# A change to a kernel

A Trainium2 kernel in raw Bass. Each change is traced through the code before it is run; then its result is given, and at the end why.

## The inputs

From the reference program:

~~~python
D_MODEL = 1024
BATCH = 1
SEQ = 1024
DEPTH = 1
DEC_BATCH = 8
DEC_SEQ = 8
PAST_LEN = 256
PAGE_SIZE = 128
HEAD_DIM = 64
N_HEADS = D_MODEL // HEAD_DIM
H_A = (3 * N_HEADS) // 8
G_B = N_HEADS // 4
H_C = N_HEADS - H_A - G_B
W_A = H_A * HEAD_DIM
W_B = G_B * HEAD_DIM
W_C = H_C * HEAD_DIM
MIX_WIDTH = W_A + W_B + W_C
GDN_CONV = 4
GDN_CHUNK = 64
CHUNK = 128
FOX_QBLOCK = 128
D_FF = 2816
FFN_CONV = 3
N_IN = 4 * W_A + 2 * H_A + 2 * W_B + 3 * W_C + H_C
EPS = 1e-6
NEG_INF = -1e30
kernel_name = 'hymba_gdn_gmlp_fox_convffn_step'
~~~

The reference program's inputs, by name, type and shape:

~~~text
x_prompt: float32 [1, 1024, 1024]
x_sample: float32 [8, 8, 1024]
state_gdn_conv: float32 [1, 8, 3, 1152]
state_gdn_S: float32 [1, 8, 6, 64, 64]
cache_fox_k: float32 [1, 20, 128, 6, 64]
cache_fox_v: float32 [1, 20, 128, 6, 64]
cache_fox_logf: float32 [1, 20, 128, 6]
state_ffn_conv: float32 [1, 8, 2, 5632]
page_table: int32 [8, 2]
c_prompt: float32 [1, 1024]
c_sample: float32 [8, 1024]
w_ada: float32 [1, 1024, 6144]
b_ada: float32 [1, 6144]
g_pre_mix: float32 [1, 1024]
g_post_mix: float32 [1, 1024]
g_pre_ffn: float32 [1, 1024]
g_post_ffn: float32 [1, 1024]
w_in: float32 [1, 1024, 3218]
w_out: float32 [1, 1024, 1024]
gdn_conv_w: float32 [1, 4, 1152]
gdn_A_log: float32 [1, 6]
gdn_dt_bias: float32 [1, 6]
gdn_norm_g: float32 [1, 64]
chunk_ln_g: float32 [1, 256]
chunk_ln_b: float32 [1, 256]
chunk_w_s: float32 [1, 4, 128, 128]
chunk_b_s: float32 [1, 4, 128]
fox_f_bias: float32 [1, 6]
w_up: float32 [1, 1024, 5632]
ffn_conv_w: float32 [1, 3, 5632]
w_down: float32 [1, 2816, 1024]
~~~

## The kernel

This version passes the check below. Parts that the changes do not touch are left out, as marked.

~~~python
from contextlib import ExitStack
import concourse.bass as bass
import numpy as np
from concourse import mybir
F32 = mybir.dt.float32
BF16 = mybir.dt.bfloat16
F32R = mybir.dt.float32r
I32 = mybir.dt.int32
ACT = mybir.ActivationFunctionType
ALU = mybir.AluOpType
AX = mybir.AxisListType
P = 128
D = 1024
KD = D // P
SEQ = 1024
NT = SEQ // P
NBATCH = 8
SSEQ = 8
NSAMP = NBATCH * SSEQ
TOK = SEQ + NSAMP
HD = 64
H_A, G_B, H_C = 6, 4, 6
# ... lines 23 to 39 left out
COLS = tuple((c, min(THIRD, TOK - c)) for c in range(0, TOK, THIRD))
REST = SEQ - 2 * THIRD
TM_PARTS = ((W_A, 2 * W_B), (0, W_A), (W_A + 2 * W_B, W_C))
# ... lines 43 to 49 left out
C_CAUS = C_ROW48 + H_C * SSEQ
C_BLK = C_CAUS + SSEQ
C_HALF = C_BLK + NBATCH
C_COMB = C_HALF + 2
C_SEL9 = C_COMB + 5 * H_A
C_END = C_SEL9 + NSEQ
D_SEL = 0
D_LVL = D_SEL + 2 * H_A * P
# ... lines 58 to 64 stand in the diff
    i, j = np.arange(P)[:, None], np.arange(P)[None, :]
    c[:, C_ID:C_ID + P] = i == j
    c[:, C_TRI:C_TRI + P] = j >= i
    c[:, C_TRI8:C_TRI8 + NSAMP] = ((j >= i) & (j // SSEQ == i // SSEQ))[:, :NSAMP]
    for q in range(4):
        for h in range(H_A):
            o = C_PAIR + (h // 2) * P + (h % 2) * HD
            c[32 * q + h, o:o + HD] = 1
# ... lines 73 to 88 left out
R_BETA, R_LNQ, R_LNK, R_LNB, R_GC, R_ND, R_REST = 0, H_A, 2 * H_A, 3 * H_A, 32, 64, 96
COMBINED = (((R_BETA, 1.0),),
            ((R_GC, -1.0), (R_LNK, -0.5)),
            ((R_GC, 1.0), (R_LNB, 1.0), (R_LNK, -0.5)),
            ((R_GC, 1.0), (R_LNQ, -0.5)),
            ((R_REST, 1.0), (R_LNK, -0.5)))
def delta_constants():
    c = np.zeros((P, D_END), np.float32)
# ... lines 97 to 105 stand in the diff
    c[:, D_BD:D_BD + P] = i // 16 == j // 16
    c[:, D_MASK:D_MASK + P] = np.where(j >= i, 0.0, NEG)
    c[:, D_MASK + P:D_MASK + 2 * P] = np.where(j > i, 0.0, NEG)
    i, j = i[:NSAMP], j[:, :NSAMP]
    same = i // SSEQ == j // SSEQ
    c[:NSAMP, D_MASK8:D_MASK8 + NSAMP] = np.where((j >= i) & same, 0.0, NEG)
    c[:NSAMP, D_MASK8 + NSAMP:D_MASK8 + 2 * NSAMP] = np.where((j > i) & same, 0.0, NEG)
    return c
def reset_rows():
    r = np.ones((2 * H_A, TOK), np.float32)
# ... lines 116 to 120 left out
    def __init__(self, eng, sem, base=0):
        self.eng, self.sem, self.base, self.n = eng, sem, base, 0
    def link(self, ins, K=None):
# ... lines 124 to 132 left out
    for sem, n in waits:
        eng.wait_ge(sem, n)
def after(eng, sem, n):
    if not (isinstance(n, int) and n <= 0):
        eng.wait_ge(sem, n)
# ... lines 138 to 143 left out
    def sem(name, ahead=0):
        taken.append(nc.alloc_semaphore(name=name))
        if ahead:
            nc.sync.sem_inc(taken[-1], ahead)
        return taken[-1]
    return sem
def flat(ap):
    return ap.rearrange("p a n -> p (a n)")
# ... lines 152 to 171 left out
def token_projection(nc, ctx, K):
    with ExitStack() as own:
        sem = stage_semaphores(nc, own)
        sb = lambda n, s, d=F32: own.enter_context(nc.sbuf_tensor(n, s, d))
# ... lines 176 to 222 left out
        ln_chain, ln_var, ln_v, ln_r, vln_set, mix_mm, ob_chain, ob_set, gate_set, half_set, ws_set, cv_out = (
            sem("tp_" + n) for n in "ln_chain ln_var ln_v ln_r vln_set mix_mm ob_chain ob_set gate_set half_set ws_set cv_out".split())
# ... lines 225 to 230 left out
        def _(sp):
# ... lines 232 to 239 left out
            def raw_load(r):
                s, i = r // 4, r % 4
                c0, n = TM_PARTS[s]
# ... lines 243 to 245 left out
                sp.dma_start(raw[:, r % 2, :, 0:n], K.w_tm_d[:, 2 * i:2 * i + 2, c0:c0 + n]).then_inc(raw_in[r % 2], 16)
# ... lines 247 to 305 left out
        def _(pool):
# ... lines 307 to 324 left out
            def lo(t):
                pool.wait_ge(hi_set, t + 1)
                pool.tensor_tensor(K.h_lo[:, :, cols(t)], hs[:, :, 0:ROWS[t]], K.h_hi[:, :, cols(t)], ALU.subtract).then_inc(lo_set, 1)
# ... lines 328 to 333 left out
            def split(r):
                s, i = r // 4, r % 4
                n = TM_PARTS[s][1]
                pool.wait_ge(whi_set, r + 1)
                pool.tensor_tensor(weights(s)[:, 1, 2 * i:2 * i + 2], raw[:, r % 2, :, 0:n], weights(s)[:, 0, 2 * i:2 * i + 2],
                                   ALU.subtract).then_inc(wlo_p, 1)
# ... lines 340 to 356 left out
        def _(pe):
# ... lines 358 to 402 left out
            def mix(t):
                n = ROWS[t]
                if t == 0:
                    pe.wait_ge(ws_set, 2)
                pe.wait_ge(vln_set, t + 1)
                after(pe, ob_set, t)
                for g in range(G_B):
                    w = wsT[:, g, :] if n == P else wsT8[:, g, :]
                    last = pe.matmul(psM[0:n, g * HD:(g + 1) * HD], w, uv[0:n, t % 2, W_B + g * HD:W_B + (g + 1) * HD],
                                     start=True, stop=True)
                last.then_inc(mix_mm, 1)
# ... lines 414 to 423 left out
            for k in range(STEPS):
# ... lines 425 to 427 left out
                if 1 <= k <= NTT:
                    mix(k - 1)
# ... lines 430 to 434 left out
        def _(act):
# ... lines 436 to 438 left out
            def norm(t):
# ... lines 440 to 443 left out
                act.activation(xt[0:n, t % 2], xt[0:n, t % 2], ACT.Copy, scale=ss[0:n, t % 2, 2:3]).then_inc(xn_set, 1)
            def collect(g):
                act.wait_ge(mod_mm, 2 * g + 2)
                after(act, comb_mm, g - 1)
                act.activation(part[:, g % 2], psP[:], ACT.Copy).then_inc(part_set, 1)
            def split(r):
                s, i = r // 4, r % 4
                n = TM_PARTS[s][1]
                act.wait_ge(raw_in[r % 2], 16 * (r // 2 + 1))
                if s == 2:
                    act.wait_ge(z_mm, NTT)
                act.activation(weights(s)[:, 0, 2 * i:2 * i + 2], raw[:, r % 2, :, 0:n], ACT.Copy).then_inc(whi_set, 1)
            def hi(t):
                act.wait_ge(h_set, t + 1)
                act.activation(K.h_hi[:, :, cols(t)], hs[:, :, 0:ROWS[t]], ACT.Copy).then_inc(hi_set, 1)
            def result(k):
# ... lines 460 to 468 left out
                else:
                    after(act, v_out[t % 2], 32 * (t // 2))
                    act.activation(vs[0:n, t % 2], z, ACT.Copy).then_inc(z_out, 1)
# ... lines 472 to 491 left out
        def _(dve):
# ... lines 493 to 502 left out
            def split(r):
                s, i = r // 4, r % 4
                n = TM_PARTS[s][1]
                dve.wait_ge(whi_set, r + 1)
                dve.tensor_tensor(weights(s)[:, 1, 2 * i:2 * i + 2], raw[:, r % 2, :, 0:n], weights(s)[:, 0, 2 * i:2 * i + 2],
                                  ALU.subtract).then_inc(wlo_d, 1)
# ... lines 509 to 534 left out
            def layernorm(t):
# ... lines 536 to 540 left out
                ln.link(dve.tensor_scalar(v, v, mv[0:n, 0:1], mv[0:n, 3:4], ALU.subtract, ALU.mult))
                ln.link(dve.tensor_tensor(v, v, lng[0:n], ALU.mult))
                dve.tensor_tensor(v, v, lnb[0:n], ALU.add).then_inc(vln_set, 1)
            def gated(t):
# ... lines 545 to 548 left out
                dve.wait_ge(mix_mm, t + 1)
# ... lines 550 to 578 left out
def feature_projection(nc, ctx, K):
    with ExitStack() as own:
        sem = stage_semaphores(nc, own)
        sb = lambda n, s, d=F32: own.enter_context(nc.sbuf_tensor(n, s, d))
# ... lines 583 to 588 left out
        yb = sb("fp_y", [P, 3, TOK])
        sq = sb("fp_sq", [P, TOK])
        rb = sb("fp_r", [2, TOK])
        ln = sb("fp_ln", [2 * H_A, TOK])
# ... lines 593 to 598 left out
        reset = sb("fp_reset", [P, TOK])
        rowx = sb("fp_rowx", [P, TOK])
        rowe = sb("fp_rowe", [P, TOK])
        logf = sb("fp_logf", [P, TOK])
        ps = [own.enter_context(nc.psum_tensor(f"fp_ps{i}", [P, 3, 512], F32)) for i in range(2)]
# ... lines 604 to 617 left out
        PIECES = ((0, 512), (512, 512), (SEQ, NSAMP))
# ... lines 619 to 621 left out
        def _(sp):
# ... lines 623 to 628 left out
            sp.dma_start(K.vx[0:NSAMP, NT], K.scr_v[SEQ:TOK]).then_inc(v_in, 16)
# ... lines 630 to 659 left out
        def _(pe):
            def norm(a, p):
                c, w = PIECES[p]
# ... lines 663 to 704 left out
            for j in range(PAIRS):
                w = K.cst[32:32 + H_A, C_PAIR + j * P:C_PAIR + (j + 1) * P]
                pe.matmul(psR[:, 16 * j:16 * j + NT], w, K.rows[32:32 + H_A, P - 1:SEQ:P], start=True, stop=True)
                last = pe.matmul(psR[:, 16 * j + 8:16 * j + 16], w, K.rows[32:32 + H_A, SEQ + SSEQ - 1:TOK:SSEQ],
# ... lines 709 to 711 left out
        def _(pool):
# ... lines 713 to 718 left out
            def split(i):
                pool.wait_ge(w_hi_set, i + 1)
                after(pool, fm_mm, i - 1)
                pool.tensor_tensor(w_lo[:, i % 2], wf[:, i % 2], w_hi[:, i % 2], ALU.subtract).then_inc(w_lo_set, 1)
# ... lines 723 to 735 left out
        def _(act):
            act.wait_ge(zero_set, 3)
            def split(i):
                act.wait_ge(w_in[i % 2], 16 * (i // 2 + 1))
                after(act, fm_mm, i - 1)
                act.activation(w_hi[:, i % 2], wf[:, i % 2], ACT.Copy).then_inc(w_hi_set, 1)
            def thirds(dst, bank):
                return ((dst[:, 0:2 * THIRD].rearrange("p (a n) -> p a n", a=2), bank[:, 0:2, 0:THIRD]),
                        (dst[:, 2 * THIRD:SEQ], bank[:, 2, 0:REST]))
            def evict(i):
# ... lines 746 to 749 left out
                for o, z in thirds(zp[:, k, TAPS_A - 1:], ps[1 - k]):
                    act.activation(o, z, ACT.Copy)
                act.activation(zs[:, k, :, TAPS_A - 1:], ps[1 - k][:, 2, REST:REST + NSAMP].rearrange("p (b s) -> p b s", s=SSEQ),
                               ACT.Copy).then_inc(fm_out, 1)
# ... lines 754 to 769 left out
            act.activation(K.rows[0:32, SEQ:TOK], sample[0:32], ACT.Sigmoid)
            for o, z in thirds(x, ps[0]):
                act.activation(o, z, ACT.Identity, bias=bias[:, 0:1])
            chain.link(act.activation(x[:, SEQ:TOK], sample, ACT.Identity, bias=bias[:, 0:1]))
# ... lines 774 to 786 left out
            for c in range(FT_C):
# ... lines 788 to 793 left out
                for o, z in thirds(K.qkc[:, c], ps[i % 2]):
                    act.activation(o, z, ACT.Copy, scale=scale)
                act.activation(K.qkc[:, c, SEQ:TOK], ps[i % 2][:, 2, REST:REST + NSAMP], ACT.Copy, scale=scale).then_inc(fm_out, 1)
# ... lines 797 to 803 left out
        def _(dve):
            dve.wait_ge(small_in, 80)
            def conv(i):
# ... lines 807 to 809 left out
                ys = yb[:, i % 3, SEQ:TOK].rearrange("p (b s) -> p b s", s=SSEQ)
# ... lines 811 to 827 left out
            def norm(a):
                after(dve, r_out, 16 * a)
                for p, (c, w) in enumerate(PIECES):
# ... lines 831 to 840 left out
            chain.link(dve.scalar_tensor_tensor(logf[64:96], x[64:96], 0.0, e[64:96], ALU.min, ALU.subtract))
            chain.link(dve.scalar_tensor_tensor(logf[0:32], x[0:32], 0.0, e[0:32], ALU.min, ALU.subtract))
# ... lines 843 to 849 left out
            dve.tensor_tensor(K.rows[96:96 + H_A, 0:SEQ].rearrange("p (t n) -> p t n", n=P),
                              g[:, :, P - 1:P].broadcast_to([H_A, NT, P]), g, ALU.subtract)
            g = K.rows[r, SEQ:TOK].rearrange("p (t n) -> p t n", n=SSEQ)
            chain.link(dve.tensor_tensor(K.rows[96:96 + H_A, SEQ:TOK].rearrange("p (t n) -> p t n", n=SSEQ),
                                         g[:, :, SSEQ - 1:SSEQ].broadcast_to([H_A, NBATCH, SSEQ]), g, ALU.subtract))
# ... lines 855 to 862 left out
def forgetting_attention(nc, ctx, K):
    with ExitStack() as own:
        sem = stage_semaphores(nc, own)
        sb = lambda n, s, d=F32: own.enter_context(nc.sbuf_tensor(n, s, d))
# ... lines 867 to 916 left out
        def spread(eng, n):
# ... lines 918 to 925 left out
            else:
                eng.activation(dst, src, ACT.Copy).then_inc(pt_act, 1)
        def output(eng, q, hh):
# ... lines 929 to 931 left out
            if eng is nc.scalar:
                eng.wait_ge(pv_mm, 2 * q + hh + 1)
                eng.activation(K.h_hi[at], src, ACT.Copy).then_inc(o_act, 1)
            else:
                eng.wait_ge(o_act, 2 * q + hh + 1)
                eng.tensor_tensor(K.h_lo[at], src, K.h_hi[at], ALU.subtract).then_inc(o_dve, 1)
# ... lines 938 to 976 left out
        def _(pe):
# ... lines 978 to 1045 left out
            pe.matmul(psO[1][0:R, 0:NSAMP], K.cst[64:64 + H_C, C_ROW48:C_ROW48 + R], K.rows[64:64 + H_C, SEQ:TOK], start=True, stop=True)\
# ... lines 1047 to 1058 left out
        def _(act):
# ... lines 1060 to 1067 left out
            def spread_c(b):
                act.wait_ge(ca_t, b + 1)
                after(act, ca_v, b)
                for ps, rows in free:
                    act.activation(ptc[rows, 0:NPAGE], ps[rows, 0:NPAGE * R].rearrange("p (c r) -> p c r", c=NPAGE), ACT.Copy)\
                        .then_inc(ca_pt, 1)
                act.activation(ptc[0:SSEQ, NPAGE], psO[1][0:SSEQ, NPAGE * R:(NPAGE + 1) * R], ACT.Copy).then_inc(ca_pt, 1)
# ... lines 1075 to 1091 left out
            for ps, rows in free:
                act.activation(K.h_hi[rows, 5:8, SEQ:TOK], ps[rows, OUT:512].rearrange("p (j t) -> p j t", j=PAIRS), ACT.Copy)\
                    .then_inc(ca_hi, 1)
        @block.vector
        def _(dve):
# ... lines 1097 to 1115 left out
            def decay_c(b):
                dve.wait_ge(page_in[b % 2], LOADS * (b // 2 + 1))
                chain.link(dve.tensor_tensor_scan(dn[:, b % 2, 0:PAST], one, dn[:, b % 2, 0:PAST], 0.0, ALU.mult, ALU.subtract))
# ... lines 1119 to 1156 left out
            for e, (ps, rows) in enumerate(free):
                dve.wait_ge(ca_hi, e + 1)
                dve.tensor_tensor(K.h_lo[rows, 5:8, SEQ:TOK], ps[rows, OUT:512].rearrange("p (j t) -> p j t", j=PAIRS),
                                  K.h_hi[rows, 5:8, SEQ:TOK], ALU.subtract).then_inc(ca_lo, 1)
def delta_rule(nc, ctx, K):
    with ExitStack() as own:
        sem = stage_semaphores(nc, own)
        sb = lambda n, s, d=F32: own.enter_context(nc.sbuf_tensor(n, s, d))
        H, G3, NP, NG = H_A, 3, NT + 1, (NT + 2) // 2
        SEQ_OF = [NT] + list(range(NT))
        SIZE = [NSAMP] + [P] * NT
# ... lines 1168 to 1177 stand in the diff
        bv = sb("dr_bv", [P, NP, H, HD])
        bm = sb("dr_bm", [96, 2, 16, 16])
        bt = sb("dr_bt", [96, NG, 16, 16])
        btT = sb("dr_btT", [96, 2, 16, 16])
        bx = sb("dr_bx", [96, 256])
        td = sb("dr_td", [P, NP, 2, H, 16])
        T = sb("dr_T", [P, 2, H, P])
        TT = sb("dr_TT", [P, 2, H, P])
        X = sb("dr_X", [P, H, P])
        ot = sb("dr_ot", [P, 2, H, P])
        R = sb("dr_R", [P, H, HD])
        oq = sb("dr_oq", [P, H, HD])
        vn = sb("dr_vn", [P, H, HD])
        osb, oo, sq = (stg[:, k, 2 * PAIRS:FT_A, :].rearrange("p w (a d) -> p (w a) d", a=2) for k in range(3))
        tok = sb("dr_tok", [P, 2, W_A + W_B])
        ss = sb("dr_ss", [P, 3, H])
        mhalf = sb("dr_mhalf", [P, H])
        S = sb("dr_S", [P, PAIRS, HD])
        S2 = sb("dr_S2", [P, PAIRS, HD])
        S0 = sb("dr_S0", [P, PAIRS, NBATCH, HD])
        pick = dc[0:NSAMP, D_SEL:D_SEL + 2 * NBATCH * HD].rearrange("p (w b d) -> p w b d", w=2, b=NBATCH)
        kqT = dc[:, D_SEL + 2 * NBATCH * HD:D_SEL + 2 * NBATCH * HD + PAIRS * 2 * NSAMP].rearrange("p (j w t) -> p j w t", j=PAIRS, w=2)
        bank = [own.enter_context(nc.psum_tensor(f"dr_ps{i}", [P, 512], F32)) for i in range(8)]
# ... lines 1201 to 1206 stand in the diff
        (ex_set, ex0_set, x_mm, x_set, y_mm, t_set, tt_set, tt6_set, kq_mm, r_set, r_chain, oq_set, vn_mm, vn_set, s_mm, o_mm,
         s2_set, s_set, osb_set, sq_set, red_set, rn_chain, rn_set, oo_set, og_set, ot_mm, h_set, hh_set) = (
            sem("dr_" + n) for n in ("ex_set ex0_set x_mm x_set y_mm t_set tt_set tt6_set kq_mm r_set r_chain oq_set vn_mm vn_set s_mm "
                                     "o_mm s2_set s_set osb_set sq_set red_set rn_chain rn_set oo_set og_set ot_mm h_set hh_set").split())
        sk_mm, sk_set, pick_set, st_mm, s0_scaled, s0_set, s_out = (
            sem("dr_" + n) for n in "sk_mm sk_set pick_set st_mm s0_scaled s0_set s_out".split())
        g_in, la_out, la_in = ([sem(f"dr_{n}{k}") for k in range(3)] for n in ("g_in", "la_out", "la_in"))
        m_in, tok_in = ([sem(f"dr_{n}{k}") for k in range(2)] for n in ("m_in", "tok_in"))
# ... lines 1215 to 1223 left out
        def substitute(eng, g):
            nb = H * blocks(GROUP[g][0]) * len(GROUP[g])
# ... lines 1226 to 1230 left out
            for r in range(15):
# ... lines 1232 to 1236 left out
                chain.link(eng.tensor_tensor(rest, rest, x, ALU.subtract))
# ... lines 1238 to 1241 left out
        def _(sp):
            sp.dma_start(dc[:], K.dcst_d).then_inc(dc_in, 16)
            def load(i):
                n, c0 = SIZE[i], START[i]
                after(sp, g_mm, 4 * (i - 2))
                sp.dma_start(stg[:, i % 3, :, 0:n], K.scr_qkv[:, :, c0:c0 + n]).then_inc(g_in[i % 3], 16)
# ... lines 1248 to 1252 left out
            def gather(g):
                after(sp, sub_set, g - 1)
                row = 0
                for i in GROUP[g]:
                    sp.wait_ge(la_out[i % 3], 32 * (i // 3 + 1))
                    nb = H * blocks(i)
                    sp.dma_start(bm[row:row + nb, g % 2], K.la_blocks(i, SIZE[i])).then_inc(m_in[g % 2], 16)
                    row += nb
            def solved(g):
                sp.wait_ge(sub_set, g + 1)
                nb = blocks(GROUP[g][0])
                rows, o = H * nb * len(GROUP[g]), 8 * H * GROUP[g][0]
# ... lines 1265 to 1267 left out
            def spread(g):
                sp.wait_ge(t_out[g], 32)
                for i in GROUP[g]:
                    n, nb = SIZE[i], blocks(i)
                    for w in range(2):
                        src = K.scr_T[w, i, 0:H * nb].rearrange("(h b) (r c) -> h b r c", h=H, r=16)
                        sp.dma_start(td[0:n, i, w], src.rearrange("h b r c -> (b r) h c")).then_inc(td_in[g], 16)
            def again(i):
                n, c0 = SIZE[i], START[i]
# ... lines 1277 to 1283 left out
                sp.dma_start(stg[:, i % 3, 0:2 * PAIRS, 0:n], K.scr_qkv[:, 0:2 * PAIRS, c0:c0 + n]).then_inc(g_in[i % 3], 16)
                for a in (1, 0):
                    sp.dma_start(la[0:n, i % 3, :, a, 0:n], K.la_at(i, n, a)).then_inc(la_in[i % 3], 16)
            def gates(i):
                n, c0 = SIZE[i], START[i]
# ... lines 1289 to 1291 left out
                sp.dma_start(tok[0:n, i % 2], K.scr_tok[c0:c0 + n]).then_inc(tok_in[i % 2], 16)
# ... lines 1293 to 1318 left out
            for i in range(4, NP):
                again(i)
                gates(i - 1)
            gates(NP - 1)
            sp.wait_ge(s0_set, PAIRS)
            sp.dma_start(K.s_S, S0[:]).then_inc(s_out, 16)
            sp.wait_ge(s_set, NP)
            sp.dma_start(K.p_S, S[:]).then_inc(s_out, 16)
# ... lines 1327 to 1332 stand in the diff
            pool.wait_ge(bt_init, 1)
            for g in range(NG):
                pool.memset(bt[:, g].rearrange("p r c -> p (r c)")[:, 0:256:17], 1.0).then_inc(bt_init, 1)
            pool.wait_ge(init, 1)
            pool.wait_ge(dc_in, 16)
            def expand(i, w):
                n, nb = SIZE[i], blocks(i)
                dst = (T, TT)[w][0:n, i % 2, :, 0:n].rearrange("p h (b c) -> p h b c", c=16)
                src = td[0:n, i, w].unsqueeze(2).broadcast_to([n, H, nb, 16])
                mask = dc[0:n, D_BD:D_BD + n].rearrange("p (b c) -> p b c", c=16).unsqueeze(1).broadcast_to([n, H, nb, 16])
                pool.wait_ge(td_in[group_of[i]], 32 * len(GROUP[group_of[i]]))
                return pool.tensor_tensor(dst, src, mask, ALU.mult)
            def masked(i, l):
                mask = dc[:, D_LVL + l * P:D_LVL + (l + 1) * P].unsqueeze(1).broadcast_to([P, H, P])
# ... lines 1347 to 1366 left out
            def gate(i):
# ... lines 1368 to 1370 left out
                pool.tensor_tensor(flat(oo[0:n]), flat(oo[0:n]), tok[0:n, i % 2, 0:W_A], ALU.mult).then_inc(og_set, 1)
# ... lines 1372 to 1394 left out
            gate(NP - 1)
        @block.tensor
        def _(pe):
            def turn_kv(i):
                n = SIZE[i]
                pe.wait_ge(g_in[i % 3], 16 * (i // 3 + 1))
                for w, ps in ((1, bank_k), (2, bank_v)):
                    after(pe, kv_out, 2 * (i - 1) + w)
# ... lines 1403 to 1410 stand in the diff
                    ps = Q[e, x]
                    pe.matmul(ps[0:n, 0:2 * nh * n], id16[0:n, 0:n], mask[:, 0:2 * nh, :], start=True, stop=False)
                    for y in range(nh):
# ... lines 1414 to 1421 stand in the diff
                n = SIZE[i]
                seen = set()
                for x, y in ((0, 0), (0, 1), (1, 0)):
                    for e in range(2):
                        h, r = 4 * x + 2 * y + e, half[e]
                        b = 2 * x + e
                        if b not in seen:
                            pe.wait_ge(e_set, exp_count(i, b))
                            seen.add(b)
                        ins = pe.matmul(Q[e, x][0:n, 2 * y * n:2 * (y + 1) * n], stg[r, i % 3, PAIRS + h // 2, 0:n],
                                        stg[r, i % 3, h // 2:2 * PAIRS:PAIRS, 0:n], start=True, stop=True)
# ... lines 1433 to 1438 stand in the diff
                decays(i)
                if i + 1 < NP:
                    turn_kv(i + 1)
                grams(i)
            def x_of(i, l, g):
                p = i - 1
                if l == 0:
                    pe.wait_ge(ex_set, 4 * p + 3)
# ... lines 1447 to 1453 left out
                for x in range(G3):
                    h = 2 * x + g
                    if l < 2:
                        last = pe.matmul(A[g][:, x * P:(x + 1) * P], ot[:, l, h, :], T[:, i % 2, h, :], start=True, stop=True)
                    else:
                        last = pe.matmul(A[g][HD:P, x * HD:(x + 1) * HD], la[0:HD, i % 3, h, 1, HD:P], T[0:HD, i % 2, h, 0:HD],
                                         start=True, stop=True)
                last.then_inc(x_mm, 1)
            def y_of(i, l, g):
# ... lines 1463 to 1468 left out
                if l < 2:
                    for x in range(G3):
                        h = 2 * x + g
                        last = pe.matmul(A[g][:, x * P:(x + 1) * P], TT[:, i % 2, h, :], X[:, h, :], start=True, stop=True)
                    last.then_inc(y_mm, 1)
                for x in range(G3):
                    h = 2 * x + g
                    if l < 2:
                        last = pe.matmul(B[g][:, x * P:(x + 1) * P], X[:, h, :], TT[:, i % 2, h, :], start=True, stop=True)
                    else:
                        last = pe.matmul(B[g][0:HD, x * HD:(x + 1) * HD], X[HD:P, h, 0:HD], TT[HD:P, i % 2, h, HD:P],
# ... lines 1480 to 1495 left out
            def new_values(i):
# ... lines 1497 to 1506 left out
                for h in range(H):
                    last = pe.matmul(ps[0:n, h * HD:(h + 1) * HD], TT[0:n, i % 2, h, 0:n], R[0:n, h, :], start=True, stop=True)
                last.then_inc(vn_mm, 1)
            def outputs(i):
# ... lines 1511 to 1513 left out
                if i:
# ... lines 1515 to 1517 left out
                    for h in range(H):
# ... lines 1519 to 1522 left out
                for h in range(H):
                    last = pe.matmul(ps[0:n, h * HD:(h + 1) * HD], la[0:n, i % 3, h, 0, 0:n], vn[0:n, h, :], start=True, stop=True)
                last.then_inc(o_mm, 1)
            def turn_out(i):
# ... lines 1527 to 1530 left out
                for j in range(PAIRS):
                    pe.transpose(C[0][:, j * n:(j + 1) * n], flat(oo[0:n])[:, j * P:(j + 1) * P], K.ident[0:n, 0:n])
# ... lines 1533 to 1553 left out
            def sample_update():
                n = NSAMP
                pe.wait_ge(oq_set, 1)
                for h in range(H):
                    pe.wait_ge(pick_set, h + 1)
                    last = pe.matmul(C[h // 2][half[h % 2], :], ko[0:n, 0, h, :], flat(pick[:, h % 2]), start=True, stop=True)
# ... lines 1560 to 1591 left out
                    y_of(i + 1, 1, 0)
                turn_out(i - 1)
                if more:
                    y_of(i + 1, 1, 1)
                    x_of(i + 1, 2, 0)
                    x_of(i + 1, 2, 1)
                    y_of(i + 1, 2, 0)
                    y_of(i + 1, 2, 1)
# ... lines 1600 to 1605 stand in the diff
            act.activation(mk16[:, 2:4], dc[:, D_MASK:D_MASK + 2 * P].rearrange("p (a t) -> p a t", a=2), ACT.Copy)
# ... lines 1607 to 1612 stand in the diff
                    act.wait_ge(la_out[i % 3], 32 * (i // 3))
                for b, (e, x, nh) in enumerate(BANK):
                    act.wait_ge(e_mm, 4 * i + b + 1)
                    for y in range(nh):
                        h = 4 * x + 2 * y + e
                        act.activation(la[0:n, i % 3, h, :, 0:n],
                                       Q[e, x][0:n, 2 * y * n:2 * (y + 1) * n].rearrange("p (a t) -> p a t", a=2), ACT.Exp,
                                       bias=K.tm[0:n, t, H + h:H + h + 1]).then_inc(e_set, 1)
            def x_out(i, l, g):
                p = i - 1
                act.wait_ge(x_mm, 6 * p + 2 * l + g + 1)
                if l < 2:
                    ins = act.activation(X[:, g::2, :], A[g][:, 0:G3 * P].rearrange("p (h c) -> p h c", h=G3), ACT.Copy)
                else:
                    ins = act.activation(X[HD:P, g::2, 0:HD], A[g][HD:P, 0:G3 * HD].rearrange("p (h c) -> p h c", h=G3), ACT.Copy)
                ins.then_inc(x_set, 1)
            def tt6(i, g):
                p = i - 1
                act.wait_ge(y_mm, 10 * p + 8 + g + 1)
                act.activation(TT[0:HD, i % 2, g::2, HD:P], B[g][0:HD, 0:G3 * HD].rearrange("p (h c) -> p h c", h=G3), ACT.Copy,
                               scale=-1.0).then_inc(tt6_set, 1)
            def values(i):
# ... lines 1635 to 1637 left out
                if i == 1:
                    act.wait_ge(pick_set, H)
                act.activation(flat(vn[0:n]), (C[2] if i else C[3])[0:n, 0:W_A], ACT.Copy).then_inc(vn_set, 1)
# ... lines 1641 to 1645 left out
            def mixed(i):
                n, c0 = SIZE[i], START[i]
                act.wait_ge(ot_mm, i + 1)
                act.activation(K.h_hi[:, 0:3, c0:c0 + n], C[0][:, 0:3 * n].rearrange("p (j c) -> p j c", j=3), ACT.Copy).then_inc(hh_set, 1)
                act.activation(K.h_hi[:, 3:5, c0:c0 + n], C[1][:, 0:2 * n].rearrange("p (j c) -> p j c", j=2), ACT.Copy).then_inc(hh_set, 1)
            act.wait_ge(sk_mm, 1)
            act.activation(kqT[:], C[0][:, 0:PAIRS * 2 * NSAMP].rearrange("p (j w t) -> p j w t", j=PAIRS, w=2), ACT.Copy)\
# ... lines 1653 to 1682 left out
        def _(dve):
            rc = Chain(dve, r_chain)
            def by_head(ap, n):
                return ap.unsqueeze(2).broadcast_to([n, H, HD])
            def prepare(i):
                n, t = SIZE[i], SEQ_OF[i]
                dve.wait_ge(kv_mm, 2 * i + 1)
                dve.tensor_tensor(ko[0:n, i], bank_k[0:n, 0:W_A].rearrange("p (h d) -> p h d", h=H),
                                  by_head(K.ec[0:n, t, 2 * H:3 * H], n), ALU.mult).then_inc(kv_out, 1)
                dve.wait_ge(kv_mm, 2 * i + 2)
                dve.tensor_tensor(bv[0:n, i], bank_v[0:n, 0:W_A].rearrange("p (h d) -> p h d", h=H),
                                  by_head(K.tm[0:n, t, 0:H], n), ALU.mult).then_inc(kv_out, 1)
                for b, (e, x, nh) in enumerate(BANK):
                    dve.wait_ge(g_mm, 4 * i + b + 1)
                    hs = slice(4 * x + e, 4 * x + 2 * nh, 2)
# ... lines 1698 to 1703 stand in the diff
                p = i - 1
                dve.wait_ge(y_mm, 10 * p + 4 * l + 2 * g + 1)
                a, b = (x[g][:, 0:G3 * P].rearrange("p (h c) -> p h c", h=G3) for x in (A, B))
                dve.tensor_tensor(T[:, i % 2, g::2], T[:, i % 2, g::2], a, ALU.subtract).then_inc(t_set, 1)
                dve.wait_ge(y_mm, 10 * p + 4 * l + 2 * g + 2)
                dve.tensor_tensor(TT[:, i % 2, g::2], TT[:, i % 2, g::2], b, ALU.subtract).then_inc(tt_set, 1)
            def residual(i):
                n, t = SIZE[i], SEQ_OF[i]
                ak, aq = K.ec[0:n, t, 0:H], K.ec[0:n, t, H:2 * H]
# ... lines 1713 to 1718 left out
                else:
                    last = dve.tensor_tensor(R[0:n], C[1][0:n, 0:W_A].rearrange("p (h d) -> p h d", h=H), by_head(ak, n), ALU.mult)
                rc.link(last)
                dve.tensor_tensor(R[0:n], bv[0:n, i], R[0:n], ALU.subtract).then_inc(r_set, 1)
# ... lines 1723 to 1726 left out
                else:
                    last = dve.tensor_tensor(oq[0:n], C[2][0:n, 0:W_A].rearrange("p (h d) -> p h d", h=H), by_head(aq, n), ALU.mult)
# ... lines 1729 to 1734 left out
            def out(i):
# ... lines 1736 to 1740 left out
                dve.tensor_tensor(flat(osb[0:n]), flat(oq[0:n]), (C[2] if i else C[3])[0:n, 0:W_A], ALU.add).then_inc(osb_set, 1)
            def mixed(i):
                n, c0 = SIZE[i], START[i]
                for w, (a, b) in enumerate(((0, 3), (3, 5))):
                    dve.wait_ge(hh_set, 2 * i + w + 1)
                    dve.tensor_tensor(K.h_lo[:, a:b, c0:c0 + n], C[w][:, 0:(b - a) * n].rearrange("p (j c) -> p j c", j=b - a),
                                      K.h_hi[:, a:b, c0:c0 + n], ALU.subtract).then_inc(h_set, 1)
# ... lines 1748 to 1751 left out
            def sums(i):
# ... lines 1753 to 1755 left out
                dve.tensor_reduce(ss[0:n, 0], sq[0:n], AX.X, ALU.add).then_inc(red_set, 1)
# ... lines 1757 to 1761 left out
            for h in range(H):
# ... lines 1763 to 1791 left out
def output_projection(nc, ctx, K):
    with ExitStack() as own:
        sem = stage_semaphores(nc, own)
        sb = lambda n, s, d=F32: own.enter_context(nc.sbuf_tensor(n, s, d))
# ... lines 1796 to 1836 left out
        def _(pool):
# ... lines 1838 to 1847 left out
            def lo(t):
                pool.wait_ge(hi_set, t + 1)
                pool.tensor_tensor(K.h_lo[:, :, cols(t)], hf[:, :, 0:ROWS[t]], K.h_hi[:, :, cols(t)], ALU.subtract).then_inc(lo_set, 1)
# ... lines 1851 to 1881 left out
        def _(act):
            def step(t):
# ... lines 1884 to 1891 left out
                act.activation(xn[0:n, k], x1[0:n, k], ACT.Copy, scale=ss[0:n, k, 6:7]).then_inc(xn_set, 1)
            def hi(t):
                act.wait_ge(h2_set, t + 1)
                act.activation(K.h_hi[:, :, cols(t)], hf[:, :, 0:ROWS[t]], ACT.Copy).then_inc(hi_set, 1)
            for kk in range(KD):
                act.wait_ge(raw_in[kk % 2], 16 * (kk // 2 + 1))
                act.activation(wo[:, 0, kk], raw[:, kk % 2], ACT.Copy).then_inc(whi_set, 1)
# ... lines 1899 to 1906 left out
        def _(dve):
            for kk in range(KD):
                dve.wait_ge(whi_set, kk + 1)
                dve.tensor_tensor(wo[:, 1, kk], raw[:, kk % 2], wo[:, 0, kk], ALU.subtract).then_inc(wlo_set, 1)
# ... lines 1911 to 1942 left out
def ffn_up(nc, ctx, K, yT):
    with ExitStack() as own:
        sem = stage_semaphores(nc, own)
        sb = lambda n, s, d=F32: own.enter_context(nc.sbuf_tensor(n, s, d))
# ... lines 1947 to 1953 left out
        cb = sb("fu_cb", [P, TOK])
# ... lines 1955 to 1957 left out
        ps = [own.enter_context(nc.psum_tensor(f"fu_ps{i}", [P, 3, 512], F32)) for i in range(2)]
# ... lines 1959 to 2002 left out
        def _(pool):
            for k in range(2):
                pool.memset(zp[:, k, 0:TAPS_F - 1], 0.0).then_inc(zero_set, 1)
            def split(i, k):
                pool.wait_ge(w_hi_set, i + 1)
                after(pool, mm, i - 1)
                pool.tensor_tensor(w_lo[:, k], wu[:, k], w_hi[:, k], ALU.subtract).then_inc(w_lo_set, 1)
            def tile(i, k):
# ... lines 2011 to 2015 left out
                pool.tensor_copy(flat(pst[:, bass.ds(i, 1)]), zp[:, k, SEQ:SEQ + TAPS_F - 1]).then_inc(copied, 1)
# ... lines 2017 to 2029 left out
        def _(act):
            act.wait_ge(zero_set, 2)
            def split(i, k):
                act.wait_ge(w_in[k], 8 * (i - k) + 16)
                after(act, mm, i - 1)
                act.activation(w_hi[:, k], wu[:, k], ACT.Copy).then_inc(w_hi_set, 1)
            def evict(i, k):
# ... lines 2037 to 2039 left out
                act.activation(zp[:, k, TAPS_F - 1:TAPS_F - 1 + 2 * THIRD].rearrange("p (a n) -> p a n", a=2),
                               ps[k][:, 0:2, 0:THIRD], ACT.Copy)
                act.activation(zp[:, k, TAPS_F - 1 + 2 * THIRD:], ps[k][:, 2, 0:REST], ACT.Copy)
                act.activation(zs[:, k, :, TAPS_F - 1:], ps[k][:, 2, REST:REST + NSAMP].rearrange("p (b s) -> p b s", s=SSEQ),
                               ACT.Copy).then_inc(out, 1)
            def gelu(j):
                act.wait_ge(conv_set, 2 * j + 2)
                act.activation(flat(yT[:, bass.ds(j, 1)]), flat(yT[:, bass.ds(j, 1)]), ACT.Gelu_apprx_tanh).then_inc(gelu_set, 1)
# ... lines 2048 to 2059 left out
        def _(dve):
            dve.wait_ge(small_in, 32)
            def conv(j, k):
# ... lines 2063 to 2065 left out
                yp = flat(y[:, :, 0:SEQ])
                ys = y[:, :, SEQ:TOK].rearrange("p a (b s) -> p (a b) s", s=SSEQ)
                dve.wait_ge(out, i + 1)
                dve.wait_ge(halo, i + 1)
                for tap in range(TAPS_F):
                    w = flat(cw[:, bass.ds(i, 1), tap:tap + 1])
# ... lines 2072 to 2083 left out
            def pair(j):
# ... lines 2085 to 2088 left out
                y = flat(yT[:, bass.ds(j, 1)])
# ... lines 2090 to 2093 left out
def ffn_down(nc, ctx, K, yT):
    with ExitStack() as own:
        sem = stage_semaphores(nc, own)
        sb = lambda n, s, d=F32: own.enter_context(nc.sbuf_tensor(n, s, d))
# ... lines 2098 to 2112 left out
        ps = [own.enter_context(nc.psum_tensor(f"fd_ps{i}", [P, D], F32)) for i in range(TP)]
# ... lines 2114 to 2160 left out
        def _(pool):
            pool.memset(mhalf[:], -0.5).then_inc(half_set, 1)
            pool.wait_ge(half_set, 1)
            def part(f, k, g, p):
                w = width(p)[0]
                after(pool, mm, g - 1)
                pool.tensor_copy(y_hi[:, k, 0:w], flat(yT[:, bass.ds(f, 1), p * W:p * W + w])).then_inc(y_hi_set, 1)
# ... lines 2168 to 2202 left out
        def _(act):
            def part(f, k, g, p):
                act.wait_ge(w_in[k], 8 * (g - k) + 16)
                after(act, mm, g - 1)
                act.activation(w_hi[:, k], wd[:, k], ACT.Copy).then_inc(w_hi_set, 1)
# ... lines 2208 to 2224 left out
        def _(dve):
            def part(f, k, g, p):
# ... lines 2227 to 2229 left out
                dve.tensor_tensor(y_lo[:, k, 0:w], flat(yT[:, bass.ds(f, 1), p * W:p * W + w]), y_hi[:, k, 0:w], ALU.subtract)
                dve.wait_ge(w_hi_set, g + 1)
                dve.tensor_tensor(w_lo[:, k], wd[:, k], w_hi[:, k], ALU.subtract).then_inc(lo_set, 1)
# ... lines 2233 to 2249 left out
def build(nc, A, O):
    K = Kernel()
    with ExitStack() as ctx:
        sb = lambda stack, n, s, d=F32, side="left": stack.enter_context(nc.sbuf_tensor(n, s, d, side=side))
        sem = lambda n: ctx.enter_context(nc.semaphore(n))
        K.x, K.cT, K.w_ada, K.b_ada, K.cst_d, K.gpre_d = A["x"], A["cT"], A["w_ada"], A["b_ada"], A["cst"], A["gpre"]
        K.dcst_d = A["dcst"]
        K.w_tm_d, K.gn_d, K.lng_d, K.lnb_d, K.wsT_d, K.wsT8_d, K.bs_d = (A[n] for n in "w_tm gn lng lnb wsT wsT8 bs".split())
        K.w_fm_d, K.gprev_d, K.gconv_d, K.bias_d, K.reset_d = (A[n] for n in "w_fm gprev gconv bias reset".split())
        K.page_table, K.ckT, K.cv, K.clf, K.s0_d = (A[n] for n in "page_table ckT cv clf s0".split())
        K.w_out_d, K.gpost_d, K.w_up_d, K.fprev_d, K.fconv_d, K.w_down_d = (
            A[n] for n in "w_out gpost w_up fprev fconv w_down".split())
        K.y, K.v_out, K.chunk_v, K.p_gconv, K.s_gconv, K.k_out, K.logf_out, K.p_S, K.s_S, K.p_fconv, K.s_fconv = (
            O[n] for n in "y v chunk_v p_gconv s_gconv k logf p_S s_S p_fconv s_fconv".split())
        K.scr = nc.dram_tensor("scr_mod", (NSEQ, 6 * D), F32).ap()
        K.scr_x = nc.dram_tensor("scr_x1", (TOK, D), F32).ap()
        K.scr_tok = nc.dram_tensor("scr_tok", (TOK, W_A + W_B), F32).ap()
        K.scr_qkv = nc.dram_tensor("scr_qkv", (P, FT_A, TOK), F32).ap()
        scr_la = nc.dram_tensor("scr_la", (NT + 1, 2, H_A * (P * P + P)), F32).ap()
        K.la_at = lambda i, n, a: head_squares(scr_la[i, a], n)
        K.la_blocks = lambda i, n: diagonal_blocks(scr_la[i, 1], n)
        K.scr_T = nc.dram_tensor("scr_T", (2, NT + 1, 8 * H_A, 256), F32).ap()
        K.scr_v = nc.dram_tensor("scr_v", (TOK, W_C), F32).ap()
        K.scr_nd = nc.dram_tensor("scr_nd", (H_C, SEQ), F32).ap()
        K.cst_in = sem("cst_in")
        with ExitStack() as mixer, ExitStack() as up:
            K.h_hi, K.h_lo = (sb(up, n, [P, KD, TOK], F32R) for n in ("h_hi", "h_lo"))
# ... lines 2277 to 2283 left out
            with ExitStack() as mix:
                K.rows = sb(mix, "rows", [P, TOK])
                K.tm = sb(mix, "tm", [P, NT + 1, 5 * H_A])
                K.ec = sb(mix, "ec", [P, NT + 1, 3 * H_A])
                K.gl = sb(mix, "gl", [P, PAIRS, 16])
                with ExitStack() as group_c:
                    K.vx = sb(group_c, "vx", [P, NT + 1, W_C])
                    K.qkc = sb(group_c, "qkc", [P, FT_C, TOK])
# ... lines 2292 to 2296 left out
            with ExitStack() as ffn:
                yT = sb(ffn, "yT", [P, KF, TOK], side="right")
# ... lines 2299 to 2306 left out
    rows = ap[0:H_A * (n // 16) * step].rearrange("(q x) -> q x", x=step)[:, 0:16 * n]
    return rows.rearrange("q (r y) -> q r y", r=16)[:, :, 0:16]
OUTS = {
    "y": (TOK, D), "v": (TOK, W_C), "chunk_v": (NSAMP, W_B), "p_gconv": (P, FT_A, TAPS_A - 1),
    "s_gconv": (P, FT_A, NBATCH, TAPS_A - 1), "k": (P, PAIRS, TOK), "logf": (H_C, TOK), "p_S": (P, PAIRS, HD),
    "s_S": (P, PAIRS, NBATCH, HD), "p_fconv": (P, 2 * KF, TAPS_F - 1), "s_fconv": (P, 2 * KF, NBATCH, TAPS_F - 1),
}
def kernel(**inputs):
# ... lines 2315 to 2318 left out
    part = lambda v: v.reshape(-1, P).T
# ... lines 2320 to 2329 left out
    bs[:, 0], bs[:NSAMP, 1] = a["chunk_b_s"][0].T, np.tile(a["chunk_b_s"][0][:, :SSEQ].T, (NBATCH, 1))
# ... lines 2331 to 2333 left out
    before = lambda s: np.ascontiguousarray(s.reshape(*s.shape[:2], -1, P).transpose(3, 2, 0, 1))
# ... lines 2335 to 2369 left out
    rows = lambda v: v.transpose(2, 1, 0).reshape(1, 1, v.shape[2], -1)
    srows = lambda v: v.transpose(2, 3, 1, 0).reshape(1, NBATCH, v.shape[3], -1)
    back = lambda v: v.reshape(*v.shape[:-1], KF, 2, P).swapaxes(-3, -2).reshape(v.shape)
    k = r["k"].transpose(2, 1, 0).reshape(TOK, H_C, HD)
    v = r["v"].reshape(TOK, H_C, HD)
    lf = r["logf"].T
# ... lines 2376 to 2386 left out
~~~

## The check

Each version is built for the chip and then run in the instruction-level simulator with its race detector on. The run must end, and the outputs must be finite and agree with the reference within bounds. A version can fail by a data race, a semaphore race, a deadlock, NaN or inf, wrong values, a read of memory that it has not written, or a refusal by the build. The simulator fills memory that was never written with NaN and refuses most reads of bytes that still belong to an earlier tile.

## Change 1, to the kernel above

~~~diff
--- before.py
+++ after.py
@@ -58,7 +58,8 @@
 D_BD = D_LVL + 2 * P
 D_MASK = D_BD + P
 D_MASK8 = D_MASK + 2 * P
-D_END = D_MASK8 + 2 * NSAMP
+D_MIX = D_MASK8 + 2 * NSAMP
+D_END = D_MIX + 2 * H_A
 def constants():
     c = np.zeros((P, C_END), np.float32)
     c[:, C_MASK:C_MASK + P] = np.where(np.arange(P)[None, :] <= np.arange(P)[:, None], 0.0, NEG)
@@ -97,9 +98,11 @@
     i, j = np.arange(P)[:, None], np.arange(P)[None, :]
     for h in range(H_A):
         for a, terms in enumerate((COMBINED[3], COMBINED[2])):
+            for q in range(3):
+                o = D_SEL + (2 * h + a) * P
+                c[32 * q + 2 * h + a, o:o + P] = 1
             for r, w in terms:
-                o = D_SEL + (2 * h + a) * P
-                c[r + h, o:o + P] = w
+                c[r + h, D_MIX + 2 * h + a] = w
     for n in range(2):
         s = 16 << n
         c[:, D_LVL + n * P:D_LVL + (n + 1) * P] = ((j // s) % 2 == 1) & (i // s == j // s - 1)
@@ -1168,10 +1171,14 @@
         START = [t * P for t in SEQ_OF]
         GROUP = [[0]] + [[2 * g - 1, 2 * g] for g in range(1, NG)]
         BANK = ((0, 0, 2), (1, 0, 2), (0, 1, 1), (1, 1, 1))
+        SPLIT = 64 + 2 * H
+        PIECES = ((SEQ, NSAMP), (0, 512), (512, 512))
         dc = sb("dr_cst", [P, D_END])
         id16 = sb("dr_id16", [P, P], BF16)
         mk16 = sb("dr_mk16", [P, 4, P], BF16)
         mk8 = sb("dr_mk8", [NSAMP, 4, NSAMP], BF16)
+        parts = sb("dr_parts", [SPLIT, TOK], BF16)
+        mid = sb("dr_mid", [2 * H, 512], BF16)
         stg = sb("dr_stg", [P, 3, FT_A, P])
         la = sb("dr_la", [P, 3, H, 2, P])
         ko = sb("dr_ko", [P, NP, H, HD])
@@ -1201,6 +1208,10 @@
         Q = {(0, 0): bank[0], (1, 0): bank[1], (0, 1): bank[2], (1, 1): bank[3]}
         bank_k, bank_v = bank[4], bank[5]
         A, B = bank[0:2], bank[2:4]
+        mixed_in = (bank[0], bank[6], bank[7])
+        sel16 = flat(X[0:SPLIT]).bitcast(BF16).rearrange("p (x t) -> p x t", x=2 * H)
+        less = flat(T[0:2 * H, 1])
+        mix_mm, sel_set, p_hi, p_less, p_mid, p_lo, p_out, p_zero = (sem("dr_" + n) for n in "mix_mm sel_set p_hi p_less p_mid p_lo p_out p_zero".split())
         C = bank[4:8]
         (dc_in, s0_in, init, m16_set, kv_mm, kv_out, e_mm, e_set, g_mm, la_set, sub_chain, sub_set, bt_init) = (
             sem("dr_" + n) for n in "dc_in s0_in init m16_set kv_mm kv_out e_mm e_set g_mm la_set sub_chain sub_set bt_init".split())
@@ -1327,6 +1338,7 @@
             sp.wait_ge(s_out, 32)
         @block.gpsimd
         def _(pool):
+            pool.memset(parts[:], 0.0).then_inc(p_zero, 1)
             pool.memset(mhalf[:], -0.5).then_inc(init, 1)
             pool.memset(S[:], 0.0).then_inc(s_set, 1)
             pool.memset(bt[:], 0.0).then_inc(bt_init, 1)
@@ -1403,8 +1415,17 @@
                     for j in range(PAIRS):
                         last = pe.transpose(ps[0:n, j * P:(j + 1) * P], stg[:, i % 3, w * PAIRS + j, 0:n], K.ident)
                     last.then_inc(kv_mm, 1)
+            def mix(p):
+                c, w = PIECES[p]
+                pe.matmul(mixed_in[p][0:2 * H, 0:w], dc[:, D_MIX:D_MIX + 2 * H], K.rows[:, c:c + w], start=True, stop=True).then_inc(mix_mm, 1)
             def decays(i):
                 n, c0 = SIZE[i], START[i]
+                if i == 0:
+                    pe.wait_ge(sel_set, 1)
+                if i in (0, 1, 5):
+                    pe.wait_ge(p_out, (1, 2, 2, 2, 2, 3)[i])
+                    pe.wait_ge(p_lo, (1, 2, 2, 2, 2, 3)[i])
+                    pe.wait_ge(p_hi, (1, 2, 2, 2, 2, 3)[i])
                 mask = mk16 if n == P else mk8
                 for b, (e, x, nh) in enumerate(BANK):
                     after(pe, la_set, 4 * (i - 1) + b + 1)
@@ -1414,8 +1435,7 @@
                         h = 4 * x + 2 * y + e
                         for a in range(2):
                             c = (2 * y + a) * n
-                            o = D_SEL + (2 * h + a) * P
-                            last = pe.matmul(ps[0:n, c:c + n], dc[:, o:o + n], K.rows[:, c0:c0 + n], start=False,
+                            last = pe.matmul(ps[0:n, c:c + n], sel16[:, 2 * h + a, 0:n], parts[:, c0:c0 + n], start=False,
                                              stop=(y == nh - 1 and a == 1))
                     last.then_inc(e_mm, 1)
             def grams(i):
@@ -1433,6 +1453,8 @@
                         if (x, y) != (0, 0):
                             ins.then_inc(g_mm, 1)
             pe.wait_ge(dc_in, 16)
+            for p in range(3):
+                mix(p)
             pe.wait_ge(m16_set, 1)
             turn_kv(0)
             for i in range(NP):
@@ -1600,6 +1622,14 @@
             turn_out(NP - 1)
         @block.scalar
         def _(act):
+            def high(p):
+                c, w = PIECES[p]
+                act.wait_ge(mix_mm, p + 1)
+                if p == 0:
+                    act.wait_ge(p_zero, 1)
+                act.activation(parts[0:2 * H, c:c + w], mixed_in[p][0:2 * H, 0:w], ACT.Copy).then_inc(p_hi, 1)
+                act.wait_ge(p_mid, p + 1)
+                act.activation(parts[32:32 + 2 * H, c:c + w], mid[:, 0:w], ACT.Copy).then_inc(p_out, 1)
             act.wait_ge(dc_in, 16)
             act.activation(id16[:], K.ident, ACT.Copy)
             act.activation(mk16[:, 0:2], dc[:, D_MASK:D_MASK + 2 * P].rearrange("p (a t) -> p a t", a=2), ACT.Copy)
@@ -1607,6 +1637,10 @@
             act.activation(mk8[:, 0:2], dc[0:NSAMP, D_MASK8:D_MASK8 + 2 * NSAMP].rearrange("p (a t) -> p a t", a=2), ACT.Copy)
             act.activation(mk8[:, 2:4], dc[0:NSAMP, D_MASK8:D_MASK8 + 2 * NSAMP].rearrange("p (a t) -> p a t", a=2), ACT.Copy)\
                 .then_inc(m16_set, 1)
+            high(0)
+            act.activation(sel16[:], dc[0:SPLIT, D_SEL:D_SEL + 2 * H * P].rearrange("p (x t) -> p x t", x=2 * H), ACT.Copy).then_inc(sel_set, 1)
+            high(1)
+            high(2)
             for i in range(NP):
                 n, t = SIZE[i], SEQ_OF[i]
                 if i >= 3:
@@ -1698,6 +1732,17 @@
                     d = la[0:n, i % 3, hs, :, 0:n]
                     dve.tensor_tensor(d, Q[e, x][0:n, 0:2 * nh * n].rearrange("p (h a t) -> p h a t", h=nh, a=2), d, ALU.mult)\
                         .then_inc(la_set, 1)
+            def split(p):
+                c, w = PIECES[p]
+                dve.wait_ge(p_hi, p + 1)
+                dve.tensor_tensor(less[:, 0:w], mixed_in[p][0:2 * H, 0:w], parts[0:2 * H, c:c + w], ALU.subtract).then_inc(p_less, 1)
+                dve.wait_ge(p_less, p + 1)
+                after(dve, p_out, p)
+                dve.tensor_copy(mid[:, 0:w], less[:, 0:w]).then_inc(p_mid, 1)
+                dve.wait_ge(p_mid, p + 1)
+                dve.tensor_tensor(parts[64:SPLIT, c:c + w], less[:, 0:w], mid[:, 0:w], ALU.subtract).then_inc(p_lo, 1)
+            for p in range(3):
+                split(p)
             for i in range(NP):
                 prepare(i)
             def t_of(i, l, g):
~~~

### Trace

1. Hunks in order.
- Constants: `D_MIX` starts at 2304 and `D_END` becomes 2316. The selectors become ones at rows 32q+2h+a; the signed weights move to 12 columns at `D_MIX`.
- `delta_rule` allocations: `parts` [76, 1088] bf16, `mid` [12, 512] bf16.
- Aliases: `sel16` over `X`, `less` over `T` slot 1, `mixed_in` over banks 0, 6 and 7; eight semaphores.
- Pool: memset of `parts`.
- PE: `mix`, new waits in `decays`, bf16 operands in place of fp32.
- ACT: `high`, and the copy into `sel16`.
- DVE: `split` three times before `prepare`.

2. Is the algebra the same? The old term was sum over r of w * rows[r+h, t], repeated on all output rows. Now `mix` gives mixed[2h+a, t] with weights c[r+h, D_MIX+2h+a] = w. For h=0, a=0 these are row 32 with 1 and row 6 with -0.5, as in `COMBINED[3]`. `sel16[:, 0, 0:n]` has ones at rows 0, 32 and 64, so the product is hi+mid+lo on each output row. For h=5, a=1 the index is 11 and the rows are 11, 43 and 75; 75 is the last of `SPLIT` = 76. The index fits and the algebra holds.

3. Is precision lost? hi is bf16 of mixed, less = mixed - hi in fp32, mid is bf16 of less, and lo is bf16 of less - mid. Three pieces carry about 24 bits. Ones are exact in bf16 and accumulation is fp32 in PSUM. Values should stay near the old ones.

4. Shapes. `X[0:76]` flattens to 768 fp32, which is 1536 bf16 = 12 x 128, matching the source width 1536. `T[0:12, 1]` flattens to 768 fp32 and w is at most 512. Mix output for w=512 is 2048 bytes, exactly one bank. All partition starts are 0, 32 or 64. The DVE subtraction has one PSUM input and one SBUF input, and it writes SBUF; ACT reads PSUM and writes bf16 to SBUF. The narrow-write trouble concerns PSUM outputs only. In `less - mid` both SBUF inputs start at partition 0, so neither the quadrant refusal nor the hang rule applies.

5. Never-written bytes? PE reads all 76 rows of `parts`. Rows 12..31 and 44..63 come from `pool.memset(parts[:], 0.0).then_inc(p_zero, 1)`. ACT has `act.wait_ge(p_zero, 1)` before its first write. DVE writes rows 64..75 after p_hi, hence after the memset. PE waits p_hi, p_out and p_lo. `sel16` is filled on rows 0..75 before sel_set, and PE waits it at i=0. Every read row has a writer.

6. Piece counts. Chunk 0 starts at 1024 and uses piece 0, with waits of 1. Chunks 1..4 cover columns 0..511, piece 1, with waits of 2 at i=1. Chunks 5..8 cover 512..1023, piece 2, with waits of 3 at i=5. Each count needs just the piece read.

7. Does a cycle form? PE issues three mixes after dc_in with no other wait. ACT high(0) waits mix_mm 1, incs p_hi to 1, then waits p_mid 1. DVE split(0) gets p_hi, incs p_less, takes its own wait, writes `mid`, p_mid 1. ACT then reaches p_out 1 and `sel_set`. split(1) needs p_hi 2 and p_out 1; split(2) needs p_hi 3 and p_out 2. PE needs `kv_out` from prepare(0) for turn_kv(1), and prepare(0) stands behind split(2), which depends only on mixes already issued. No ring appears. Each new semaphore is raised only by compute instructions of one engine, so no wait can be met by different increments.

8. Races on the small buffers? RAW `less` is covered by p_less, RAW `mid` by p_mid, and the DVE read of `parts` by p_hi. Rewriting `mid` at p=1 waits p_out 1, the ACT read; the earlier DVE reads precede in the strict-FIFO DVE queue, and further waits intervene.

9. PSUM banks. Bank 0: mix(0) writes, ACT reads after mix_mm, DVE reads only after p_hi. PE decays(0) overwrites it after `pe.wait_ge(p_lo, 1)` and p_hi 1, so both readers are finished. Banks 6 and 7 are read by split(1) and split(2); decays, grams and turn_kv use 0..5. Later `C[2]`, `C[3]` users follow decays(5), which waits p_lo 3. The Trainium skill's PSUM page makes same-bank access by two engines a collision even for reads, and the p_hi gate separates ACT from DVE.

10. Can `X` be overwritten while `sel16` is live? decays(8) still reads it. ACT's x_out writes `X` after `x_mm`, incremented by PE matmuls issued after the full NP loop. The TensorE page says matmuls complete in program order, so every reader is done. No other early writer of `X` is printed.

11. Can `T` slot 1 be overwritten under `less`? Pool expand(1, 0) waits `td_in` of group 1, which descends from sub_set, m_in, la_out and chunk 1's la_set. DVE increments la_set after all splits. The chain orders it. expand(0) touches slot 0.

12. `pick` and `kqT` overlay `D_SEL`. The old readers were all decays on PE; now ACT reads once before sel_set, earlier. Their writers' waits are left out in part, but the new reader only moves earlier in time.

13. Space. Growth is 48+2176+1024 = 3248 bytes. Printed delta tensors: dc 9264, id16/mk16/mk8 1792, parts+mid 3200, stg 13824 (with FT_A 9), la 18432, ko+bv 27648, bm 2048, bt 5120, btT 2048, bx 1024, td 6912, T+TT 12288, X 3072, ot 6144, R/oq/vn 4608, tok 5120, ss+mhalf 96, S+S2 1536, S0 6144: 130320. h_hi/h_lo add 69632, rows 4352, tm/ec/gl 1920: 206224. The printed fields of `K.cst` come to at least roughly 3.7 KB, so near 210000 against about 212,800. Lines 2277 to 2283 may hold more, so the total cannot be closed. About 3 KB is left for them, which is a real risk of a refused build.

14. Weighing: no ordering, value or count fault is found. The riskiest new access is `sel16` inside `X`, closed by x_out's wait on x_mm behind the whole PE decay loop. The open danger is space, followed by the `bitcast` of a flattened view, which no printed line shows used before. The forecast is a pass, with a build refusal as the main alternative.

Verdict before the run: it passes the check (chance of passing: 77 in 100).

### Result

The version failed with a data race.

~~~text
RaceCondition: Single-core race (core 0)
WRITE(dr_T) without proper synchronization with prior op READ(dr_T) which is DVE instruction #646, but this WRITE is only synchronized with DVE instructions through #645.
Prior Instruction I-8646 : DVE TensorTensor wait:S[dr_p_mid]>=1 out=[dt.bfloat16@dr_parts_set+70656:[[1088, 12], [1, 64]]] in=[dt.float32@dr_T_set+768:[[1536, 12], [1, 64]], dt.bfloat16@dr_mid_set:[[512, 12], [1, 64]]] op=AluOpType.subtract  update:S[dr_p_lo]++1
Current Instruction I-8648 : DVE TensorTensor wait:S[dr_p_hi]>=2 out=[dt.float32@dr_T_set+768:[[1536, 12], [1, 512]]] in=[dt.float32@dr_ps6_set:[[512, 12], [1, 512]], dt.bfloat16@dr_parts_set:[[1088, 12], [1, 512]]] op=AluOpType.subtract  update:S[dr_p_less]++1
~~~

## Trying a fix

The message names a write after read on `dr_T`, where `less` lies. DVE #646 (I-8646) is the low-part subtraction of `split(0)`: it reads 64 columns of `less` and raises `p_lo`. I-8648, the first subtraction of `split(1)`, rewrites `less` after `dve.wait_ge(p_hi, p + 1)`. Nothing it has waited on covers #646; the reported ordering ends at #645, the `mid` copy that raised `p_mid`. Queue order on DVE does not prove that read finished. The fault was set off by change 1's first `tensor_tensor` in `split`. A repair can wait for `p_lo` to reach p before that write. The same wait covers the reuse of `less` in `split(2)`, and the DVE reads of `mid`, which `p_out` alone leaves open. A wait before the copy would be too late.

~~~diff
--- before.py
+++ after.py
@@ -1736,4 +1736,5 @@
                 c, w = PIECES[p]
                 dve.wait_ge(p_hi, p + 1)
+                after(dve, p_lo, p)
                 dve.tensor_tensor(less[:, 0:w], mixed_in[p][0:2 * H, 0:w], parts[0:2 * H, c:c + w], ALU.subtract).then_inc(p_less, 1)
                 dve.wait_ge(p_less, p + 1)
~~~

At p=1 and p=2 the wait needs `p_lo` 1 and 2, raised by the previous `split` on the same queue, so `less` is free, DVE's reads of `mid` are covered (ACT's read is left to `p_out`) and no cycle arises. At p=0 `after` emits nothing. No memory is added, and the build already succeeded. The remaining risk is a hidden fault in the later reuse of `T`, `X` or `D_SEL`, whose waits are partly left out; their dependency chains look sound, so a pass is expected. Chance of passing: 89 in 100.

The patched version passed the check.

The run confirms that the one added wait clears the race and that no other fault was hidden; the patched version was not run on a chip. It cures the reported fault: DVE's first subtraction of a piece now waits for the low part of the piece before it. The cause says of `mid` that "`p_out` alone leaves open" DVE's reads; the later `dve.wait_ge(p_less, p + 1)` already closes them. The forecast's words on the later reuse of `T`, `X` and `D_SEL` rest partly on left-out lines; the passing run shows that the check finds no fault there, and the printed code does not show every wait.

## Why change 1 failed

The rule comes from the message: the checker wants a wait or an explicit drain that covers the last reader even between two DVE instructions on one queue. Before the change there was no `less`; among the printed lines, the first writer of `T` slot 1 was Pool's `expand`, held by `td_in`.

Harm on a chip is unclear, as neither version was run on one. By the model of held instructions on the Trainium skill's VectorE page, the first subtraction of `split(1)` is held: its output starts in quadrant 0 and that of the low-part subtraction in quadrant 2, so it starts only when that one has finished. That makes loss from this write-after-read unlikely, but the page calls it a model and no run here tests it.

The trace in hindsight. Step 8 went wrong: "the earlier DVE reads precede in the strict-FIFO DVE queue, and further waits intervene". It rested on queue order and named no DVE wait. For `mid`, the only buffer whose reuse it listed, such a wait exists: `p_less` at p + 1, raised by a DVE instruction later than the last reader. It never listed reuse of `less`, whose last reader raises only `p_lo`. Step 14's "no ordering, value or count fault is found" inherits the omission.

Listing who waits `p_lo` would have shown PE alone, while the same `split` waits its own `p_less` and `p_mid`, a sign that order within DVE was being given by semaphores.

Step 13 saw a real risk in space and step 14 made a build refusal the main alternative; the version of change 1 was built and run as far as the race, and the patched version has the same tensors, so the space suffices. The bitcast doubt in step 14 falls likewise. Step 7's absence of a cycle holds in the patched version as well.

To carry over. When a loop reuses an unrotated scratch buffer, find its last reader on each engine, and any DMA that reads it, and check that a wait (or, for a reader on the writer's own queue, an explicit drain) before the next trip's first writer covers each of them, even when reader and writer are on the same Vector queue. The wait may be on the reader's own semaphore or, as for `mid`, on one raised by a later compute instruction of that queue; a wait that reaches only an earlier instruction does not cover the reader.
